# A change to a kernel

A Trainium2 kernel in raw Bass. Each change is traced through the code before it is run; then its result is given, and at the end why.

## The inputs

From the reference program:

~~~python
D_MODEL = 1024
BATCH = 1
SEQ = 256
DEPTH = 1
MEM_LEN = 256
D_MIX = D_MODEL
HEAD_DIM = 64
NSA_HEADS = 8
NSA_KV_GROUPS = 2
NSA_HPG = NSA_HEADS // NSA_KV_GROUPS
CMP_BLOCK = 32
CMP_STRIDE = 16
SLC_BLOCK = 64
SLC_TOPK = 16
WINDOW = 512
Q_BLOCK = 128
RWKV_HEADS = 8
RWKV_DIM = RWKV_HEADS * HEAD_DIM
DECAY_LORA = 64
ICLR_LORA = 64
GATE_LORA = 128
GN_EPS = HEAD_DIM * 1e-5
X_HEADS = 4
X_HEAD_DIM = D_MODEL // X_HEADS
N_EXPERTS = 32
TOP_K = 4
D_EXPERT = D_MODEL
SWIGLU_LIMIT = 7.0
SWIGLU_ALPHA = 1.702
MOE_ROW_BLOCK = 256
RMS_EPS = 1e-6
NEG_INF = -1e30
BIG = 1e9
NSA_SPLITS = (NSA_HEADS * HEAD_DIM,) + (NSA_KV_GROUPS * HEAD_DIM,) * 6 + (NSA_HEADS * 3,)
RWKV_SPLITS = (RWKV_DIM, RWKV_DIM, RWKV_DIM, DECAY_LORA, ICLR_LORA, GATE_LORA)
NSA_PROJ = sum(NSA_SPLITS)
RWKV_PROJ = sum(RWKV_SPLITS)
P_TOTAL = NSA_PROJ + RWKV_PROJ
kernel_name = "nsa_rwkv7_hybrid_moe_block"
~~~

The reference program's inputs, by name, type and shape:

~~~text
x: float32 [1, 256, 1024]
mem: float32 [1, 256, 1024]
norm_mix_g: float32 [1, 1024]
w_in: float32 [1, 1024, 3096]
q_norm_g: float32 [1, 64]
k_cmp_norm_g: float32 [1, 64]
k_slc_norm_g: float32 [1, 64]
k_win_norm_g: float32 [1, 64]
cmp_pe_k: float32 [1, 32, 64]
cmp_pe_v: float32 [1, 32, 64]
cmp_k_w1: float32 [1, 2048, 64]
cmp_k_w2: float32 [1, 64, 64]
cmp_v_w1: float32 [1, 2048, 64]
cmp_v_w2: float32 [1, 64, 64]
rwkv_mu: float32 [1, 1792]
rwkv_w0: float32 [1, 512]
rwkv_w_up: float32 [1, 64, 512]
rwkv_a0: float32 [1, 512]
rwkv_a_up: float32 [1, 64, 512]
rwkv_g_up: float32 [1, 128, 512]
rwkv_k_k: float32 [1, 512]
rwkv_k_a: float32 [1, 512]
rwkv_r_k: float32 [1, 8, 64]
rwkv_ln_w: float32 [1, 512]
rwkv_ln_b: float32 [1, 512]
w_out: float32 [1, 1024, 1024]
norm_x_g: float32 [1, 1024]
norm_mem_g: float32 [1, 1024]
xq_w: float32 [1, 1024, 1024]
xk_w: float32 [1, 1024, 1024]
xv_w: float32 [1, 1024, 1024]
xq_norm_g: float32 [1, 256]
xk_norm_g: float32 [1, 256]
xo_w: float32 [1, 1024, 1024]
norm_ffn_g: float32 [1, 1024]
router_w: float32 [1, 1024, 32]
router_b: float32 [1, 32]
mlp1_w: float32 [1, 32, 1024, 2048]
mlp1_b: float32 [1, 32, 2048]
mlp2_w: float32 [1, 32, 1024, 1024]
mlp2_b: float32 [1, 32, 1024]
~~~

## The kernel

This version passes the check below. Parts that the changes do not touch are left out, as marked.

~~~python
from contextlib import ExitStack
import numpy as np
import concourse.bass as bass
from concourse import mybir
P = 128
F32 = mybir.dt.float32
I32 = mybir.dt.int32
ALU = mybir.AluOpType
ACT = mybir.ActivationFunctionType
AX = mybir.AxisListType.X
T = 256
TT = T // P
# ... lines 13 to 18 left out
CMP, STRIDE = 32, 16
NCMP = T // STRIDE - CMP // STRIDE + 1
X_H, X_HD = 4, 256
NE, TOPK = 32, 4
# ... lines 23 to 25 left out
ITEMS = NE + EXTRA
# ... lines 27 to 29 left out
PIECE = 4096
PIECES = 24576 // PIECE
W1_PIECES = 8192 // PIECE
# ... lines 33 to 57 left out
for _name, _rows in VROWS:
    VCOL[_name] = sum(r for n, r in VROWS[:len(VCOL)])
NV = sum(r for _, r in VROWS)
# ... lines 61 to 72 left out
def build(nc, a, out):
    ctx = ExitStack()
    with ctx:
        sems = {}
        def sem(name):
            if name not in sems:
                sems[name] = ctx.enter_context(nc.semaphore(name))
            return sems[name]
# ... lines 81 to 95 left out
        before = sb("before", P)
# ... lines 97 to 149 left out
        kswT, vsw = view(hn, 1024, 2, T), view(hn, 1536, 2, TT, P)
        ksT, kwT, vs, vw = kswT[:, 0], kswT[:, 1], vsw[:, 0], vsw[:, 1]
        kcT = view(onT[:, :, :].rearrange("p a b -> p (a b)"), 0, 4, P)
        nsq = view(onT[:, :, :].rearrange("p a b -> p (a b)"), 512, 2, T)
        orf = orT[:, :, :].rearrange("p a b -> p (a b)")
        XC = view(orf, 0, 2, CMP // 2, NSA_G, NCMP)
        nrs = view(orf, 512, 2, T)
        S2 = view(qx, 0, 2, 4, T)
        PT = view(hnT[:, :, :].rearrange("p a b -> p (a b)"), 0, 2, 2, 4, P)
        memT = view(ox, 0, KD, T)
        qxT = view(qx, 0, KD, T)
        oxT = view(qx, 0, KD, T)
        vxm = view(vx, 0, TT, D)
        xg = view(hn, 0, KD, T)
        xss = view(mixT[:, :, :].rearrange("p a b -> p (a b)"), 0, KD, T)
        mss = view(qx, 0, KD, T)
        xs = view(hn, 0, 4, MEM)
        xpt = view(hn, 1024, 2, 2, T)
        h = view(hnT[:, :, :].rearrange("p a b -> p (a b)"), 0, TT, D)
        hf = xv[:, VPAD:]
        xgT, actv, actT = view(hf, 0, KD, PAIR), view(hf, 1024, 512), view(hf, 1536, 4, P)
        gl, ll, sg = (view(early, 256 * i, 256) for i in range(3))
        selg, sel = view(early, 768, TT, P), view(early, 1024, TT, PAIR)
        selgT = [view(early, 1280 + 256 * par, TT, P) for par in range(2)]
        gate4, gateT = view(early, 1536, TT, 4, NE), view(early, 1536, TT, P)
        yb = view(early, 1792, 512)
        bias1, bias2 = view(early, 2304, 512), view(early, 1792, 512)
        kf = early[:, 2816:3648]
        lw, left = (view(kf, 72 * i, TT, NE + 8 - TOPK) for i in range(2))
        le = view(kf, 192, TT, NE)
        chosen = view(kf, 256, TT, NE)
        gsm, best = view(kf, 384, TT, NE), view(kf, 448, TT, 8)
        extra, upto, off = (view(kf, 512 + NE * i, NE) for i in range(3))
        top = view(kf, 640, TT)
        made, held, held_again = view(early, 0, EXTRA, NE), view(hf, 1024, EXTRA, NE), view(early, 512, EXTRA, NE)
        blk_of, exp_of, it4 = (view(kf, 704 + EXTRA * i, EXTRA) for i in range(3))
        tabf = view(kf, 768, 64)
        iotas = sb("iotas", P)
        of_expert = sb("of_expert", ICOLS)
        hot = sb("hot", SLOTS)
        ident32 = sb("ident32", NE)
        reve = sb("reve", NE)
        aheads = [(view(ox, 0, 2048), mixT[:, :, :].rearrange("p a b -> p (a b)")), (view(vx, 0, 2048), kxT[:, :, :].rearrange("p a b -> p (a b)")),
# ... lines 193 to 198 stand in the diff
            return wsl[:, (j % WSLOTS) * 2048:(j % WSLOTS + 1) * 2048]
        slot_values = wsl[:, (WSLOTS - 1) * 2048:]
        def wjob(j):
            return slot(j).rearrange("p (k n) -> p k n", k=8)
        INV = [("D2", "DT", "D", "B2", None), ("D2T", "D", "DT", "B3", "PP"), ("F1", "DT", None, None, "B5"),
               ("D4", "B3", "B2", "B6", None), ("D4T", "B2", "B3", "B7", "B1"), ("Q1", "PP", "B5", "B4", None),
               ("F8T", "B6", "B7", None, "B2"), ("Q2", "B1", "B4", "B3", None), ("P8", "B2", "B3", "PP", None),
               ("P8T", "PP", None, "B5", None), ("T1", "E1T", "PP", None, "B6"), ("M1", "B5", "B6", "B7", None),
               ("M1T", "B7", None, "B2", None), ("T2", "E2T", "B7", None, "B3"), ("M2", "B2", "B3", "PP", None)]
        COPIED = [name for name, _, _, dst, plus in INV if plus is None]
        TAKEN = [name for name, _, _, dst, plus in INV if dst and plus]
        ADDED = [name for name, _, _, dst, plus in INV if plus]
        NEEDS = {"D4": ["D2", "D2T"], "D4T": ["D2", "D2T"], "Q1": ["F2T", "F1"], "F8T": ["D4", "D4T"],
                 "Q2": ["F4T", "Q1"], "P8": ["F8T", "Q2"], "P8T": ["P8"], "T1": ["P8"], "M1": ["P8T", "T1"],
                 "M1T": ["M1"], "T2": ["M1"], "M2": ["M1T", "T2"]}
        BUF = {"D": GM[:, 0], "DT": DT3[:, 0], "E1T": DT3[:, 1], "E2T": DT3[:, 2],
               "B1": B1, "B2": B2, "B3": B3, "B4": B4, "B5": B5, "B6": B6, "B7": B7, "PP": PP}
        def inv_done(name, half=1):
            if name in COPIED:
                return "inv_copied", 2 * COPIED.index(name) + half + 1
            if name in TAKEN:
                return "inv_taken", 2 * TAKEN.index(name) + half + 1
            name = {"F2T": "D2T", "F4T": "D4T"}.get(name, name)
            return "inv_added", 2 * ADDED.index(name) + half + 1
        def matrix(q, tt, p):
            return 8 * q + 4 * tt + p
        units = [(tt, j) for tt in range(TT) for j in range(4)]
        ORDER = [('xk', 0), ('cmpin',), ('xk', 1), ('kxn', 0), ('xkn', 0), ('tok', 0), ('parts', 0), ('xkn', 1),
                 ('kxn', 1), ('xk', 2), ('parts', 1), ('g3',), ('xk', 3), ('xkn', 2), ('inv', 0), ('kxn', 2),
                 ('inv', 1), ('xkn', 3), ('cmp',), ('cmph',), ('xv', 0), ('score', 0), ('score', 1), ('cmpout',),
                 ('kcn',), ('exp', 0), ('exp', 1), ('xv', 1), ('gates',), ('coef', 0), ('cmpsc',), ('xv', 2),
                 ('turnp', 0), ('turnc', 0), ('coef', 1), ('inv', 2), ('tok', 3), ('inv', 3), ('kxn', 3), ('pv', 0),
                 ('turnp', 1), ('turnc', 1), ('inv', 4), ('score', 2), ('inv', 5), ('xv', 3), ('inv', 6), ('exp', 2),
                 ('score', 3), ('inv', 7), ('exp', 3), ('coef', 2), ('pv', 1), ('akv',), ('inv', 8), ('turnp', 2),
                 ('coef', 3), ('score', 4), ('turnp', 3), ('exp', 4), ('inv', 9), ('exp', 5), ('score', 5), ('pv', 2),
                 ('pv', 3), ('inv', 10), ('coef', 4), ('coef', 5), ('xv', 4), ('inv', 11), ('turnp', 4), ('tok', 1),
                 ('inv', 12), ('inv', 13), ('turnp', 5), ('score', 6), ('exp', 6), ('pv', 4), ('score', 7),
                 ('inv', 14), ('exp', 7), ('xv', 5), ('coef', 6), ('z',), ('coef', 7), ('tok', 2), ('qt',), ('pv', 5),
                 ('chunk', 0), ('xv', 6), ('chunk', 1), ('turnp', 6), ('y', 0), ('pv', 6), ('turnp', 7), ('chunk', 2),
                 ('pv', 7), ('chunk', 3), ('ymean', 0), ('y', 1), ('xv', 7), ('ymean', 1), ('yvar', 0), ('yvar', 1)]
        CROSS = [('project', 0), ('project', 1), ('norm', 0), ('score', 0), ('score', 1), ('prob', 0), ('project', 2),
                 ('prob', 1), ('norm', 1), ('project', 3), ('norm', 2), ('turn', 0), ('turn', 1), ('score', 2),
# ... lines 241 to 248 left out
        def ready(eng, *name):
            bank, number = tiles[name]
            eng.wait_ge(sem("tile_ready"), number + 1)
            return bank
        @block.tensor
        def _(pe):
            owners = {}
            def tile(*name, freed, bank=None):
                n = sum(1 for other in tiles if other[0] != "o")
                if bank is None:
                    bank = n % 7
                if bank in owners:
                    own, value = owners[bank]
                    pe.wait_ge(sem(own), value)
                owners[bank] = freed
                tiles[name] = (bank, n)
                return psum[:, bank, :]
# ... lines 266 to 286 left out
            def keep_busy(times):
                for _ in range(times):
# ... lines 289 to 340 left out
            for b in range(4):
                for k in range(KD):
                    for par in range(2):
                        mm = pe.matmul(t[64 * par:64 * par + 64, b * P:(b + 1) * P], w[:, k, 64 * b:64 * b + 64],
                                       hnT[:, k, par:T:2], start=k == 0, stop=k == KD - 1)
# ... lines 346 to 460 left out
            def inv_step(s):
                name, lhs, rhs, _, _ = INV[s]
# ... lines 463 to 469 left out
                for n in range(8):
                    for h in range(2):
                        r = slice(64 * h, 64 * h + 64)
                        for o in range(2):
                            moving = identc[r, :] if rhs is None else BUF[rhs][r, 8 * o + n, :]
# ... lines 475 to 641 left out
            def pv_step(u):
# ... lines 643 to 646 left out
                if j == 0:
                    out_tile[0] = tile("o", tt, freed=("on", tt + 1), bank=7)
# ... lines 649 to 685 left out
            def crossed_sum(last):
                pe.wait_ge(sem("part_squares" if last else "squares_added"), 8)
                if not last:
                    tile("ss", "crossed", freed=("token_rs", 6))
                t = psum[:, tiles["ss", "crossed"][0], :]
                for tt in range(TT):
                    for c in range(2 if last else 1):
                        part = sq[1][:, c] if last else sqs[:, 0]
                        mm = pe.matmul(t[:, NE * tt:NE * tt + NE], part[:, tt * P:(tt + 1) * P], ones[:, 0:NE],
                                       start=not last and tt == 0, stop=last and c == 1, skip_group_check=True)
                if last:
                    mm.then_inc(sem("tile_ready"), 1)
            pe.wait_ge(sem("on"), 2)
# ... lines 699 to 757 left out
                    pe.wait_ge(sem("on"), 2)
# ... lines 759 to 779 left out
            def turn_rows(half):
                pe.wait_ge(sem("h_added"), 2 * half + 6)
                for tt in range(TT):
                    t = tile("rows", tt, half, freed=("h_rows", 2 * half + tt + 1))
                    for k in range(4):
                        mm = pe.transpose(t[:, k * P:(k + 1) * P], hT[:, 4 * half + k, tt * P:(tt + 1) * P], ident[:, :])
                    mm.then_inc(sem("tile_ready"), 1)
            for j in range(4):
                if j == 0:
                    tile("xout", 0, freed=("h_added", 5), bank=7)
                    xout_part(3).then_inc(sem("tile_ready"), 1)
                    continue
                loaded(J_XO[j])
                t = tile("xout", j, freed=("h_added", j + 5))
                project(t, wjob(J_XO[j]), oxT).then_inc(sem("tile_ready"), 1)
                if j >= 1:
                    router_step(j - 1)
            turn_rows(0)
            crossed_sum(False)
            router_step(3)
            crossed_sum(True)
            pe.wait_ge(sem("logits_T"), 1)
            t = tile("logits", freed=("chosen", 1))
            for tt in range(TT):
                mm = pe.matmul(t[:, tt * NE:(tt + 1) * NE], logT[:, tt * P:(tt + 1) * P], ident32[:, :],
                               start=True, stop=True)
            mm.then_inc(sem("tile_ready"), 1)
            turn_rows(1)
            keep_busy(6)
            pe.wait_ge(sem("chosen"), 1)
            t = tile("places", freed=("places", 1))
            pe.matmul(t[:, 0:2 * NE], before[:, :], chosen[:, :, :], start=True, stop=False, skip_group_check=True)
            pe.matmul(t[:, NE:2 * NE], ones[:, :], chosen[:, 0, :], start=False, stop=True, skip_group_check=True) \
              .then_inc(sem("tile_ready"), 1)
            t = tile("counts", freed=("places", 2), bank=6)
            pe.matmul(t[:, 0:NE], ones[:, :], chosen[:, 0, :], start=True, stop=False)
            pe.matmul(t[:, 0:NE], ones[:, :], chosen[:, 1, :], start=False, stop=True) \
              .then_inc(sem("tile_ready"), 1)
            def gather():
                for k in range(KD):
                    for tt in range(TT):
                        mm = pe.matmul(psum[:, 4 + k // 4, k % 4 * PAIR:(k % 4 + 1) * PAIR], h[:, tt, k * P:(k + 1) * P],
                                       sel[:, tt, :], start=tt == 0, stop=tt == 1)
                    if k % 4 == 3:
                        mm.then_inc(sem("gathered"), 1)
            def scatter(par):
                for tt in range(TT):
                    for o2 in range(2):
                        r = slice(64 * o2, 64 * o2 + 64)
# ... lines 829 to 836 stand in the diff
                return pe.matmul(psum[64 * half:64 * half + 64, 4 + n, :], hot[r, :], bias1[r, :],
                                 start=not last, stop=last)
            def hidden(i, par, n, stage, ahead, last):
                for k in range(KD):
                    if stage == 0 and n == 0 and k == 4:
                        pe.wait_ge(sem("slots_in"), 2)
                    at = 8192 * n + 1024 * k
                    c = at // PIECE
                    parts = aheads[ahead] if c == 0 and ahead is not None else (None, None)
                    w = parts[k % 4 // 2]
                    if w is not None:
                        if k == 0:
                            pe.wait_ge(sem(f"ahead_in_{ahead}"), 16 if parts[1] is None else 32)
# ... lines 850 to 856 stand in the diff
                                       xgT[:, k, SLOTS * par:SLOTS * par + SLOTS],
                                       w[:, at + 512 * half:at + 512 * half + 512],
                                       start=stage == 0 and k == 0, stop=stage > 0 and k == KD - 1)
                    if 1024 * (k + 1) % PIECE == 0:
                        mm.then_inc(sem("piece_used"), 1)
                        if last and par and n and k == 3:
                            turn_act(i, 0)
                    elif stage == 0 and n == 0 and k < 2:
                        mm.then_inc(sem("quarter_used"), 1)
                    elif stage == 0 and (n, k) in ((0, 5), (1, 1)):
                        mm.then_inc(sem("half_used"), 1)
                if stage == 0:
                    pe.wait_ge(sem("hot"), 1)
                    for g in (2 * n, 2 * n + 1):
                        mm = hidden_bias(g, last=True)
                    mm.then_inc(sem("first_sums"), 1)
            def turn_act(i, n):
                pe.wait_ge(sem("swiglu"), i * 2 + 2 + n)
                pe.wait_ge(sem("act_out"), i * 2 + 1 + n)
# ... lines 876 to 882 stand in the diff
                        if m < len(late):
# ... lines 884 to 890 stand in the diff
                                           ring[:, at + 512 * o2:at + 512 * o2 + 512],
                                           start=at == 16384, stop=at == 24576 - 1024)
                        if (at + 1024) % PIECE == 0:
                            mm.then_inc(sem("piece_used"), 1)
                        elif stage == 0 and n == 0 and m == 1:
                            mm.then_inc(sem("half_used"), 1)
            def item(j, par, stage, ahead=None, last=False):
                i = j * 2 + par
                first = stage == 0
                pe.wait_ge(sem("slots_in"), 1 if first else j * 2 + 2)
                pe.wait_ge(sem("swiglu"), i * 2 + 1)
                if not first:
                    pe.wait_ge(sem("hot"), i + 1)
                    for g in range(4):
                        hidden_bias(g)
                hidden(i, par, 0, stage, ahead, last)
                pe.wait_ge(sem("gated"), i + 1)
                pe.wait_ge(sem("y_out"), i + 1)
                for tt in range(TT):
                    mm = pe.transpose(psum[:, 7, tt * P:(tt + 1) * P], selg[:, tt, :], ident[:, :])
                mm.then_inc(sem("gated_turned"), 1)
                if last and par:
                    scatter(1 - par)
                if first:
                    pe.wait_ge(sem("gate_spread"), 1)
                    for tt in range(TT):
                        mm = pe.transpose(psum[:, 6, tt * P:(tt + 1) * P],
                                          gate4[:, tt, :, :].rearrange("p a b -> p (a b)"), ident[:, :])
                    mm.then_inc(sem("gate_turned"), 1)
                hidden(i, par, 1, stage, ahead, last)
                if first:
# ... lines 922 to 932 stand in the diff
                    for g in range(4):
                        r = slice(NE * g, NE * g + NE)
                        pe.matmul(psum[:, g, :], gateT[r, g // 2, :], bias2[r, :], start=True, stop=False,
                                  skip_group_check=True)
                else:
                    scatter(1 - par)
                turn_act(i, 1)
                if par:
                    pe.wait_ge(sem("selected"), j + 2)
                    gather()
                for n in range(2):
                    second(i, n, (0, 1), stage)
            keep_busy(4)
            pe.wait_ge(sem("selected"), 1)
            pe.wait_ge(sem("h_rows"), 4)
            gather()
            pe.wait_ge(sem("bias_in"), 32)
            item(0, 0, 0)
            item(0, 1, 1)
            pe.wait_ge(sem("tabled"), 1)
            last_pair = pe.value_load(tabi[0:1, 0:1], min_val=NE // 2 - 1, max_val=(ITEMS + 1) // 2 - 1)
# ... lines 954 to 969 stand in the diff
                        pe.wait_ge(sem("y_out"), last_pair * 2 + 3 + side)
                    cols = slice(256 * side, 256 * side + 256)
                    for o2 in range(2):
                        r = slice(64 * o2, 64 * o2 + 64)
                        mm = pe.matmul(psum[:, 2 * tt + o2, cols], selgT[1][r, tt, :], yb[r, cols],
                                       start=False, stop=False, skip_group_check=True)
                        if side:
                            mm.then_inc(sem("scattered"), 1)
        def xmean(i):
            return st[:, 64 + 2 * i:66 + 2 * i]
        def xscale(i):
            return st[:, 48 + 2 * i:50 + 2 * i]
        def xback(i):
            return st[:, 56 + 2 * i:58 + 2 * i]
        def unit_stat(kind, u):
            at = 48 + 8 * kind + 4 * (u % 2)
            return st[:, at:at + 4]
        @block.vector
        def _(dve):
            counts = {}
            def link(ins, name="vector_step"):
                counts[name] = counts.get(name, 0) + 1
                ins.then_inc(sem(name), 1)
                dve.wait_ge(sem(name), counts[name])
            def stt(o, x, s, y, op0, op1):
                return dve.scalar_tensor_tensor(out=o, in0=x, scalar=s, in1=y, op0=op0, op1=op1)
            for c in range(4):
                dve.wait_ge(sem(f"first_in_{c}"), 32 if c < 3 else 16)
                ks = slice(2 * c, 2 * c + 2)
                g = vec("norm_mix_g", 2 * c, 2).unsqueeze(2)
                link(dve.tensor_tensor(xg[:, ks, :], hT[:, ks, :], bcast(g, P, 2, T), ALU.mult), "x_gained")
                dve.wait_ge(sem("norm_squares"), c + 1)
                link(dve.tensor_tensor(xss[:, 2 * c, :], xss[:, 2 * c, :], xss[:, 2 * c + 1, :], ALU.add), "norm_summed")
            dve.wait_ge(sem("rms_ready"), 1)
            for c in range(4):
                ks = slice(2 * c, 2 * c + 2)
                link(dve.tensor_tensor(hnT[:, ks, :], xg[:, ks, :], bcast(xrs.unsqueeze(1), P, 2, T), ALU.mult),
                     "normed")
            link(dve.memset(shifted[:, :, :, 0:1], 0.0))
            b = ready(dve, "job", J_LORA)
            link(dve.tensor_tensor(shifted[:, 0, :, 1:T + 1], view(psum[:, b, :], 0, 2, T),
                                   bcast(xrs.unsqueeze(1), P, 2, T), ALU.mult), "lora_taken")
# ... lines 1012 to 1016 left out
            for half in range(2):
                ks = slice(4 * half, 4 * half + 4)
                g = vec("norm_mem_g", 4 * half, 4).unsqueeze(2)
# ... lines 1020 to 1036 left out
            for half in range(2):
                ks = slice(4 * half, 4 * half + 4)
# ... lines 1039 to 1094 left out
            def cmpin_step():
                dve.wait_ge(sem("kc_copied"), 1)
                half = STRIDE // 2
                for kind in range(2):
                    kc = kcT[:, 2 * kind:2 * kind + 2, :].rearrange("p g (c m) -> p m g c", m=half)
                    for l1 in range(2):
                        pos = peT[:, kind, half * l1:half * (l1 + 1)].unsqueeze(2)
                        for g in range(NSA_G):
                            link(dve.tensor_tensor(XC[:, kind, half * l1:half * (l1 + 1), g, :],
                                                   kc[:, :, g, l1:l1 + NCMP], bcast(pos, P, half, NCMP), ALU.add),
# ... lines 1105 to 1139 left out
            def inv_step(s):
                _, _, _, dst, plus = INV[s]
                if plus is None:
# ... lines 1143 to 1301 left out
            def choose(j):
                for tt in range(TT):
                    for par in range(2):
                        ins = dve.tensor_scalar(sel[:, tt, SLOTS * par:SLOTS * par + SLOTS], iotas[:, 0:SLOTS],
                                                rank[:, tt, bass.ds(j * 2 + par, 1)], st[:, 6 + tt:7 + tt],
# ... lines 1307 to 1384 left out
            dve.sem_inc(sem("swiglu"), 1)
            dve.sem_inc(sem("gated_turned"), 1)
# ... lines 1387 to 1391 left out
            def item(j, par, first=False, last=False):
                i = j * 2 + par
                dve.wait_ge(sem("gated_turned"), i + 1)
                for tt in range(TT):
                    ins = dve.tensor_scalar(selg[:, tt, :], iotas[:, :], rank[:, tt, bass.ds(i, 1)],
                                            gate[:, tt, bass.ds(i, 1)], ALU.is_equal, ALU.mult)
                ins.then_inc(sem("gated"), 1)
                if not par and not last:
                    choose(j + 1)
                if first:
                    first_tables()
                for n in range(2):
                    if first:
                        dve.wait_ge(sem("first_sums"), n + 1)
                    else:
                        dve.wait_ge(sem("piece_used"), i * PIECES + W1_PIECES * (n + 1))
                    dve.wait_ge(sem("swiglu"), i * 2 + 1 + n)
                    dve.tensor_scalar(gl, psum[:, 4 + n, 0:256], 7.0, None, ALU.min).then_inc(sem("glu"), 1)
                    dve.tensor_scalar(ll, psum[:, 4 + n, 256:512], 7.0, -7.0, ALU.min, ALU.max) \
                       .then_inc(sem("lin"), 1)
                    dve.wait_ge(sem("lin"), i * 2 + n + 1)
                    stt(ll, ll, 1.0, gl, ALU.add, ALU.mult).then_inc(sem("glin"), 1)
                    dve.wait_ge(sem("glin"), i * 2 + n + 1)
                    dve.wait_ge(sem("sig"), i * 2 + n + 1)
                    dve.tensor_tensor(actv[:, n * 256:(n + 1) * 256], ll, sg, ALU.mult) \
                       .then_inc(sem("swiglu"), 1)
                    if n == 0:
                        dve.wait_ge(sem("gated_turned"), i + 2)
                        dve.tensor_copy(selgT[par], view(psum[:, 7, 0:256], 0, TT, P)).then_inc(sem("selgT"), 1)
                light(i + 1)
                if first:
                    second_tables()
                if par and not last:
                    fill_slots(j + 1)
            item(0, 0, first=True)
            item(0, 1)
            last_pair = dve.value_load(tabi[0:1, 0:1], min_val=NE // 2 - 1, max_val=(ITEMS + 1) // 2 - 1)
            with dve.Fori(1, last_pair) as j:
                for par in range(2):
                    item(j, par)
            for par in range(2):
                item(last_pair, par, last=True)
            for tt in range(TT):
                dve.wait_ge(sem("scattered"), last_pair * 2 + 2 + 2 * tt)
                dve.tensor_copy(h[:, tt, 0:512], psum[:, 2 * tt, :]).then_inc(sem("out_left"), 1)
        @block.scalar
        def _(act):
# ... lines 1439 to 1464 left out
            for half in range(2):
                ks = slice(4 * half, 4 * half + 4)
# ... lines 1467 to 1555 left out
            def inv_step(s):
                _, _, _, dst, plus = INV[s]
                if plus is not None:
# ... lines 1559 to 1690 left out
            for half in range(2):
                for tt in range(TT):
                    b = ready(act, "rows", tt, half)
                    link(f(h[:, tt, 512 * half:512 * half + 512], psum[:, b, :], ACT.Copy), "h_rows")
# ... lines 1695 to 1697 left out
            act.sem_inc(sem("act_out"), 1)
            act.sem_inc(sem("y_out"), 1)
            act.wait_ge(sem("gate_turned"), 1)
            f(gateT, view(psum[:, 6, 0:256], 0, TT, P), ACT.Copy).then_inc(sem("gate_taken"), 1)
            def item(i, last=False):
                def gate_half(n):
                    act.wait_ge(sem("glu"), i * 2 + n + 1)
                    f(sg, gl, ACT.Sigmoid, scale=1.702).then_inc(sem("sig"), 1)
                def take_turned(n):
                    act.wait_ge(sem("act_turned"), i * 2 + n + 1)
                    f(actT[:, 2 * n:2 * n + 2, :], view(psum[:, 6, n * 256:(n + 1) * 256], 0, 2, P),
                      ACT.Copy).then_inc(sem("act_out"), 1)
                gate_half(0)
                if last:
                    take_turned(0)
                    gate_half(1)
                else:
                    gate_half(1)
                    take_turned(0)
                take_turned(1)
                act.wait_ge(sem("piece_used"), i * PIECES + PIECES)
                for cols in ((slice(0, 256), slice(256, 512)) if last else (slice(0, 512),)):
                    f(yb[:, cols], psum[:, 7, cols], ACT.Copy).then_inc(sem("y_out"), 1)
            item(0)
            act.wait_ge(sem("tabled"), 1)
            last_item = act.value_load(tabi[0:1, 62:63], min_val=NE - 1, max_val=ITEMS)
            with act.Fori(1, last_item) as i:
                item(i)
            item(last_item, last=True)
# ... lines 1727 to 1732 left out
        def _(pool):
# ... lines 1734 to 1830 left out
            add_squares("crossed")
        @block.sync
        def _(sp):
            def job_in(j):
                if j >= WSLOTS:
                    sp.wait_ge(sem("tile_ready"), last_tile(j - WSLOTS) + 1)
                if j == J_VALUES:
                    sp.dma_start(slot_values, a["w_values"]).then_inc(sem(f"weights_in_{j % WSLOTS}"), 16)
                else:
                    sp.dma_start(slot(j), a["w_front"][j]).then_inc(sem(f"weights_in_{j % WSLOTS}"), 16)
            LAST = {J_KC: ("kc",), J_VALUES: ("values", 1), J_KEYS: ("keys",), J_Q: ("q", 0), J_Q + 1: ("q", 1),
                    J_CMP: ("cmp",)}
            def last_tile(j):
                if j in LAST:
                    return tiles[LAST[j]][1]
                if j in J_XV:
                    return tiles["xv", 2 * J_XV.index(j) + 1][1]
                for at, name in ((J_XO, "xout"), (J_XQ, "xq"), (J_OUT, "wout"), (J_XK, "xk")):
                    if j in at:
                        return tiles[name, at.index(j)][1]
                return tiles["job", j][1]
            for c in range(4):
                cols = slice(VPAD + 512 * c if c else 0, VPAD + 512 * c + 512)
                sp.dma_start(xv[:, cols], a["x_T"][:, cols]).then_inc(sem(f"first_in_{c}"), 16)
            sp.wait_ge(sem("first_in_0"), 32)
            job_in(1)
            job_in(2)
            sp.dma_start(memT, a["mem_T"]).then_inc(sem("mem_in"), 16)
            sp.dma_start(lora, a["lora"]).then_inc(sem("mem_in"), 16)
            sp.dma_start(smalls[:, :], a["smalls"]).then_inc(sem("mem_in"), 16)
            def piece(e, c, at=None, name=None):
                lo, hi = at or (PIECE * c, PIECE * (c + 1))
                sp.dma_start(ring[:, lo:hi], a["mlp_w"][bass.ds(e, 1), :, lo:hi].rearrange("e p f -> p (e f)")) \
                  .then_inc(sem(name or f"piece_in_{c}"), 16)
            def piece_ahead(n, half):
                last_use = {(0, 0): [("wout", 3), ("xv", 7)], (2, 0): [("xout", 2)], (2, 1): [("xout", 3)],
                            (3, 0): [("xout", 3)]}
                if (n, half) in ((1, 0), (5, 0)):
                    sp.wait_ge(sem("ox"), X_H)
                elif n == 4:
                    sp.wait_ge(sem("inv_copied"), 2 * len(COPIED))
                    if half:
                        sp.wait_ge(sem("pv_done"), 8)
# ... lines 1874 to 1880 stand in the diff
                job_in(j)
                if j == J_OUT[2]:
                    piece_ahead(4, 0)
                    sp.wait_ge(sem("rwkv_out"), 2)
                if j >= J_OUT[2] and left:
                    piece(0, left.pop(0))
            piece_ahead(0, 0)
            piece_ahead(0, 1)
            piece_ahead(4, 1)
            piece_ahead(1, 0)
            piece_ahead(1, 1)
            sp.dma_start(bias1, a["mlp_b1"]).then_inc(sem("bias_in"), 16)
            sp.dma_start(bias2, a["mlp_b2"]).then_inc(sem("bias_in"), 16)
            piece_ahead(5, 0)
            for n in (2, 3):
                for half in range(2):
                    piece_ahead(n, half)
            def item(i, e, which=range(PIECES)):
                for c in which:
                    sp.wait_ge(sem("piece_used"), i * PIECES + (c + 1 - PIECES))
                    piece(e, c)
            for q in range(2):
                sp.wait_ge(sem("quarter_used"), q + 1)
                piece(1, 0, at=(q * PIECE // 4, (q + 1) * PIECE // 4))
            sp.wait_ge(sem("piece_used"), 1)
            piece(1, 0, at=(PIECE // 2, PIECE))
            for c in range(1, PIECES):
                half = PIECE * c + PIECE // 2
                if c in (1, 2, 4):
                    sp.wait_ge(sem("half_used"), (1, 2, 4).index(c) + 1)
                    piece(1, c, at=(PIECE * c, half))
                sp.wait_ge(sem("piece_used"), c + 1)
# ... lines 1913 to 1930 stand in the diff
                sp.wait_ge(sem("piece_used"), before_last * PIECES + (c + 1))
                piece(e, c)
            sp.wait_ge(sem("piece_used"), before_last * PIECES + PIECES - 1)
            piece(e, PIECES - 2, at=(16384, 16384 + 2048))
            piece(e, PIECES - 2, at=(16384 + 2048, 16384 + 4096), name="late_in_0")
            sp.wait_ge(sem("piece_used"), before_last * PIECES + PIECES)
            piece(e, PIECES - 1, at=(24576 - 4096, 24576 - 2048))
            piece(e, PIECES - 1, at=(24576 - 2048, 24576 - 1024), name="late_in_1")
            piece(e, PIECES - 1, at=(24576 - 1024, 24576), name="late_in_2")
            for tt in range(TT):
                sp.wait_ge(sem("out_left"), tt + 1)
                sp.dma_start(out[0, tt * P:(tt + 1) * P, 0:512], h[:, tt, 0:512]).then_inc(sem("out_done"), 16)
            sp.wait_ge(sem("out_done"), 64)
_INS = ["x_T", "mem_T", "smalls", "lora", "w_front", "w_values", "mlp_w", "mlp_b1", "mlp_b2"]
def laid_out(inputs):
    w = np.empty((NE, P, 24576), np.float32)
    w1 = inputs["mlp1_w"][0].reshape(NE, KD, P, 2, 2, 256, 2)
    w[:, :, 0:16384].reshape(NE, P, 2, KD, 2, 2, 256)[...] = w1.transpose(0, 2, 3, 1, 4, 6, 5)
    w2 = inputs["mlp2_w"][0].reshape(NE, 2, 2, 2, P, D)
    w[:, :, 16384:].reshape(NE, P, 2, 2, 2, D)[...] = w2.transpose(0, 4, 1, 2, 3, 5)
    b1 = inputs["mlp1_b"][0].reshape(NE, 2, 2, 256, 2).transpose(1, 2, 0, 4, 3).reshape(P, 512)
    b2 = inputs["mlp2_b"][0].reshape(NE, 2, 512).transpose(1, 0, 2).reshape(64, 512)
    tiled = {name: np.ascontiguousarray(inputs[name][0].reshape(T, KD, P).transpose(2, 1, 0)) for name in ("x", "mem")}
    columns = {name: inputs[name][0].reshape(-1, P).T if rows > 1 or inputs[name][0].size == P
               else np.concatenate([inputs[name][0].reshape(HD, 1)] * 2) for name, rows in VROWS}
    pe = [inputs[name][0].reshape(CMP // 2, P).T for name in ("cmp_pe_k", "cmp_pe_v")]
    cw2 = np.concatenate([inputs["cmp_k_w2"][0], inputs["cmp_v_w2"][0]])
    rw = inputs["router_w"][0].reshape(KD, P, NE).transpose(1, 0, 2).reshape(P, KD * NE)
    rb = np.broadcast_to(inputs["router_b"][0][None, :], (P, NE))
    smalls = np.concatenate([*pe, cw2, rw, rb], axis=1)
    vectors = np.concatenate([*[columns[name] for name, _ in VROWS], np.zeros((P, VPAD - NV), np.float32)], axis=1)
    lora = np.stack([np.concatenate([inputs["rwkv_w_up"][0], inputs["rwkv_a_up"][0]]), inputs["rwkv_g_up"][0]], axis=1)
    w_in = inputs["w_in"][0].reshape(KD, P, -1).transpose(1, 0, 2)
    heads = w_in[:, :, C_Q:C_Q + 512].reshape(P, KD, NSA_G, 2, 2, HD)
    out_nsa = inputs["w_out"][0, 0:512].reshape(NSA_G, 4, HD, D).transpose(0, 2, 1, 3).reshape(P, 4, D)
    out_rwkv = inputs["w_out"][0, 512:].reshape(4, P, D).transpose(1, 0, 2)
    w_out = np.concatenate([out_nsa, out_rwkv], axis=1)
    front = np.empty((len(JOBS), P, 2048), np.float32)
    for j, (name, c) in enumerate(JOBS):
        if name == "w_in":
            w_j = w_in[:, :, c:c + 256]
        elif name == "values":
            w_values = np.concatenate([w_in[:, :, c0:c0 + n] for c0, n in ((C_VS, P), (C_VW, P), (C_GL, 24))], axis=2)
# ... lines 1974 to 1985 left out
    return {"x_T": np.concatenate([vectors, tiled["x"].reshape(P, KD * T)], axis=1), "mem_T": tiled["mem"], "smalls": smalls, "lora": lora, "w_front": front,
            "w_values": w_values.reshape(P, KD * VALUES), "mlp_w": w, "mlp_b1": b1,
# ... lines 1988 to 2003 left out
~~~

## The check

Each version is built for the chip and then run in the instruction-level simulator with its race detector on. The run must end, and the outputs must be finite and agree with the reference within bounds. A version can fail by a data race, a semaphore race, a deadlock, NaN or inf, wrong values, a read of memory that it has not written, or a refusal by the build. The simulator fills memory that was never written with NaN and refuses most reads of bytes that still belong to an earlier tile.

## Change 1, to the kernel above

~~~diff
--- before.py
+++ after.py
@@ -193,6 +193,7 @@
                   (view(wsl, 2048, 2048), view(wsl, 4096, 2048)), (view(qx, 0, 2048), view(wsl, 0, 2048)),
                   (view(spare, 0, 2048), view(spare, 2048, 2048)), (view(hn, 0, 2048), None)]
         AHEAD_AT = 10
+        COARSE = AHEAD_AT + 2 * len(aheads)
         def vec(name, i=0, n=1):
             return vecs[:, VCOL[name] + i:VCOL[name] + i + n]
         def slot(j):
@@ -829,8 +830,13 @@
                         mm = pe.matmul(psum[:, 2 * tt + o2, :], selgT[par][r, tt, :], yb[r, :],
                                        start=False, stop=False, skip_group_check=True)
                 mm.then_inc(sem("scattered"), 1)
-            def landed(i, c, stage):
-                loads = i + 1 if stage == 0 else i + (3, 2, 2, 1, 2, 1)[c]
+            def landed(i, c, stage, last):
+                at = i
+                if stage == 2 and c % 2:
+                    if not last:
+                        return
+                    at = COARSE
+                loads = i + 1 if stage == 0 else at + (3, 2, 2, 1, 2, 1)[c]
                 pe.wait_ge(sem(f"piece_in_{c}"), loads * 16)
             def hidden_bias(g, last=False):
                 n, half, r = g // 2, g % 2, slice(NE * g, NE * g + NE)
@@ -850,7 +856,7 @@
                         at = at % 2048
                     else:
                         if at % PIECE == 0 or parts[0] is not None and k == 2:
-                            landed(i, c, stage)
+                            landed(i, c, stage, last and par)
                         w = ring
                     for half in range(2):
                         mm = pe.matmul(psum[64 * half:64 * half + 64, 4 + n, :],
@@ -876,7 +882,7 @@
                 for m in (2 * n, 2 * n + 1):
                     mm = pe.transpose(psum[:, 6, m * P:(m + 1) * P], actv[:, m * P:(m + 1) * P], ident[:, :])
                 mm.then_inc(sem("act_turned"), 1)
-            def second(i, n, sides, stage, late=()):
+            def second(i, n, sides, stage, last=False, late=()):
                 pe.wait_ge(sem("act_out"), i * 2 + 2 + n)
                 for q in sides:
                     for m in range(2):
@@ -884,7 +890,7 @@
                             pe.wait_ge(sem(late[m]), 16)
                         at = 16384 + 4096 * n + 2048 * q + 1024 * m
                         if at % PIECE == 0:
-                            landed(i, at // PIECE, stage)
+                            landed(i, at // PIECE, stage, last)
                         for o2 in range(2):
                             mm = pe.matmul(psum[64 * o2:64 * o2 + 64, 7, :],
                                            actT[:, 2 * n + m, 64 * q:64 * q + 64],
@@ -922,11 +928,11 @@
                     pe.wait_ge(sem("gate_taken"), 1)
                 pe.wait_ge(sem("selgT"), i + 1)
                 if last and par:
-                    second(i, 0, (0,), stage)
+                    second(i, 0, (0,), stage, True)
                     turn_act(i, 1)
-                    second(i, 0, (1,), stage, late=("late_in_0",))
-                    second(i, 1, (0,), stage)
-                    second(i, 1, (1,), stage, late=("late_in_1", "late_in_2"))
+                    second(i, 0, (1,), stage, True, late=("late_in_0",))
+                    second(i, 1, (0,), stage, True)
+                    second(i, 1, (1,), stage, True, late=("late_in_1", "late_in_2"))
                     return
                 turn_act(i, 0)
                 if first:
@@ -954,16 +960,16 @@
             with pe.Fori(1, AHEAD_AT // 2) as j:
                 for par in range(2):
                     item(j, par, 1)
-            for a in range(len(aheads)):
-                item((AHEAD_AT + a) // 2, a % 2, 1, ahead=a)
-                for bank in range(4) if a == len(aheads) - 1 else ():
+            for a in range(2 * len(aheads)):
+                item((AHEAD_AT + a) // 2, a % 2, 1, ahead=None if a % 2 else a // 2)
+                for bank in range(4) if a == 2 * len(aheads) - 1 else ():
                     pe.matmul(psum[:, bank, :], ident[:, :], h[:, bank // 2, bank % 2 * 512:bank % 2 * 512 + 512],
                               start=False, stop=False, skip_group_check=True)
-            with pe.Fori((AHEAD_AT + len(aheads)) // 2, last_pair) as j:
+            with pe.Fori(COARSE // 2, last_pair) as j:
                 for par in range(2):
-                    item(j, par, 1)
+                    item(j, par, 2)
             for par in range(2):
-                item(last_pair, par, 1, last=True)
+                item(last_pair, par, 2, last=True)
             for tt in range(TT):
                 for side in range(2):
                     if tt == 0:
@@ -1874,7 +1880,7 @@
                 elif (n, half) in last_use:
                     sp.wait_ge(sem("tile_ready"), max(tiles[use][1] for use in last_use[n, half]) + 1)
                 lo = 2048 * half
-                sp.dma_start(aheads[n][half], a["mlp_w"][AHEAD_AT + n, :, lo:lo + 2048]) \
+                sp.dma_start(aheads[n][half], a["mlp_w"][AHEAD_AT + 2 * n, :, lo:lo + 2048]) \
                   .then_inc(sem(f"ahead_in_{n}"), 16)
             left = list(range(PIECES))
             for j in range(WSLOTS, len(JOBS)):
@@ -1913,18 +1919,26 @@
                 piece(1, c, at=(half if c in (1, 2, 4) else PIECE * c, PIECE * (c + 1)))
             with sp.Fori(2, AHEAD_AT) as i:
                 item(i, i)
-            for i in range(AHEAD_AT, AHEAD_AT + 5):
+            for n in range(len(aheads)):
+                i = AHEAD_AT + 2 * n
+                if aheads[n][1] is None:
+                    sp.wait_ge(sem("piece_used"), (i - 1) * PIECES + 1)
+                    piece(i, 0, at=(PIECE // 2, PIECE))
+                else:
+                    sp.sem_inc(sem("piece_in_0"), 16)
                 item(i, i, range(1, PIECES))
-            sp.sem_inc(sem("piece_in_0"), 16 * 5)
-            piece(AHEAD_AT + 5, 0, at=(PIECE // 2, PIECE))
-            item(AHEAD_AT + 5, AHEAD_AT + 5, range(1, PIECES))
-            with sp.Fori(AHEAD_AT + 6, NE - 2) as i:
-                item(i, i)
+                item(i + 1, i + 1)
+            def coarse_item(i, e):
+                for c in range(0, PIECES, 2):
+                    sp.wait_ge(sem("piece_used"), i * PIECES + (c + 2 - PIECES))
+                    piece(e, c, at=(PIECE * c, PIECE * (c + 2)))
+            with sp.Fori(COARSE, NE - 2) as i:
+                coarse_item(i, i)
             sp.wait_ge(sem("tabled"), 1)
             last_item = sp.value_load(tabi[0:1, 62:63], min_val=NE - 1, max_val=ITEMS)
             with sp.Fori(NE - 2, last_item) as i:
                 e = sp.value_load(tabi[0:1, bass.ds(i + 1, 1)], min_val=0, max_val=NE - 1)
-                item(i, e)
+                coarse_item(i, e)
             e = sp.value_load(tabi[0:1, bass.ds(last_item + 1, 1)], min_val=0, max_val=NE - 1)
             before_last = sp.value_load(tabi[0:1, 61:62], min_val=NE - 2, max_val=ITEMS - 1)
             for c in range(PIECES - 2):
~~~

### Trace

1. Hunks in order.
 - `COARSE = AHEAD_AT + 2 * len(aheads)`: new constant.
 - `landed` takes `last`, and for stage 2 skips odd `piece_in_c`, or waits on them at a count based on `COARSE`.
 - `hidden` passes `last and par`; `second` gains `last`.
 - The final item passes `True`.
 - PE runs 12 items, not 6, with ahead buffers on even ones; later items run with stage 2.
 - `piece_ahead` loads expert `AHEAD_AT + 2 * n`.
 - SP: `sem_inc` on `piece_in_0` moves into the ahead loop, odd items load fully, and later items load two pieces per DMA into `ring`.

2. Constants. The list shows two `aheads` pairs per printed row: ox/mixT, vx/kxT, wsl/wsl, qx/wsl, spare/spare, hn/None. That is 6 entries, so `COARSE` is 22. `PIECES` is 6 and `W1_PIECES` is 2. PE's `Fori(11, last_pair)` has `last_pair` at least 15, and SP's `Fori(22, 30)` is not empty.

3. Do the counts on `piece_in_0` still reach what PE asks for? Item 0 gives 1 load; item 1 gives 3 (two quarters and a half), so 4 = 1+3. Items 2 to 9 bring it to 12 loads, which is 9+3. Items 10 to 19 then add one each: a `sem_inc` on even items, a DMA on odd ones, total 22. Item 20 adds the half piece: 23 = 20+3, matching `landed(20, 0, 1)` at k=2. Item 21 gives 24. The totals agree.

4. Do the other counts agree? For c=1, items up to 21 give 23 loads; coarse items add none; the last item's single `piece(e, 1)` makes 24 = `COARSE`+2. For c=3 and c=5 the last item makes 23 = 22+1. Even c keeps one increment per item, so `at = i` holds. Does the skip of odd c leave bytes unguarded? The coarse DMA covers `PIECE * c` to `PIECE * (c + 2)` and signals `piece_in_{c}`, which PE awaits at even c before it reads either half. The full 16 means all data landed, so the odd half is covered.

5. Can a coarse DMA overwrite bytes still being read? It waits for `i * PIECES + (c + 2 - PIECES)`. For i=22, c=0 that is 128 = 21*6+2, both pieces of item 21 used. For c=4 it is 132, the whole item. PE still increments `piece_used` six times per item, so this closes. The par 0 item of the last pair receives `last and par` = False and takes the coarse form, and SP's loop over `last_item` loads it in that form.

6. Ahead items. a=0 gives item(5, 0, ahead=0), a=1 item(5, 1, None), a=10 item(10, 0, ahead=5), a=11 item(10, 1, None). Expert 10+2n matches item 10+2n. The ahead semaphore waits are 32, or 16 for hn, with two or one loads of 16. The buffers are now kept until item 20; the printed expert phase writes none of them. The left-out lines cannot be examined.

7. The moved increment: is it ordered against the waits on the same semaphore? Old order: the items 10 to 14 were issued first, each piece waiting on `piece_used`; the last such wait, i=14 and c=5, needs 84, so PE had finished item 13 and so had long passed item 9's wait on `piece_in_0`. Only then came `sem_inc(sem("piece_in_0"), 16 * 5)`.

8. New order, by hand. SP's loop ends with `item(9, 9)`. Its c=0 waits for `piece_used` >= 49 and issues the DMA that takes `piece_in_0` from 176 to 192. Its c=5 waits for 54, meaning PE finished item 8, and issues piece 5. The next instruction for n=0 is `sp.sem_inc(sem("piece_in_0"), 16)`, since `aheads[0][1]` is not None. No wait stands between.

9. PE's item 9 asks `landed(9, 0, 1)`: 9+3 = 12 loads, so `piece_in_0` >= 192. Has anything SP waited on shown that this wait is over, or that the item 9 DMA landed? 54 counts item 8's last piece; item 9's first use would be 55, and SP does not wait for it until piece 1..5 of item 10, whose first wait is 10*6+2-6 = 56, after the increment. So the increment of 16 can arrive while the count is still 176 plus a partial DMA.

10. Can queue order help? SP's increment is on the sequencer and does not wait for DMA completion. The Trainium skill's DMA page says a semaphore shared between several increments in flight can be filled before the data lands. Here 176+16 = 192 meets PE's wait with item 9's piece 0 wholly unlanded. PE would then read `ring[:, 0:4096]` holding expert 8's weights or a half-written mix.

11. Does timing usually hide it? The item 9 piece 0 DMA is issued five pieces before the increment, so in a likely run it lands first and values are right. Nothing orders it, however, and a check on semaphore ordering does not depend on the arrival time. The same shape repeats at n=1 to 4: item 11's piece 0 load precedes an unguarded `sem_inc` for item 12, and so on up to item 18. For n=5 the line `sp.wait_ge(sem("piece_used"), (i - 1) * PIECES + 1)` is 115, item 19's piece 0 used, so that branch is guarded.

12. Remaining places. The calls `second(i, n, (0, 1), stage)` fit the new signature, `late` is passed by keyword, and the wider DMA is a contiguous row slice of 8192 floats ending at 24576 for c=4, in bounds. No wait is left without its increments, and each load in SP's item loops waits only for pieces of the item before it, so a deadlock does not follow.

13. Weighing. Counts, bounds and buffers close. The one fault is the `sem_inc` on `piece_in_0` at n=0 to 4, unordered against the pending DMA increment and PE's wait for that load (192 at n=0). It is present on every schedule as an ordering fault; stale weights would follow only on some. The forecast is a semaphore race, met first at item 9's wait; a data race on `ring` is its consequence.

Verdict before the run: it fails with a semaphore race (chance of passing: 7 in 100).

### Result

The version failed with a semaphore race.

~~~text
SemaphoreRace: PE (I-2584) waits for semaphore $191 piece_in_0 >= 192, which can be met by SP (I-6515) (incremented it to 192) and also by SP (I-6556) (incremented it to 208): on hardware the wait may pass after either.
~~~

## Trying a fix

Steps 8 to 10 found it: PE's wait for `piece_in_0` >= 192 is item 9's, SP's 192 is its load, and SP's 208 is the `sem_inc` at n=0. The existing wait for `piece_used` (55 at n=0) must guard both branches, mending n=1 to 4 also.

~~~diff
--- before.py
+++ after.py
@@ -1922,6 +1922,6 @@
             for n in range(len(aheads)):
                 i = AHEAD_AT + 2 * n
+                sp.wait_ge(sem("piece_used"), (i - 1) * PIECES + 1)
                 if aheads[n][1] is None:
-                    sp.wait_ge(sem("piece_used"), (i - 1) * PIECES + 1)
                     piece(i, 0, at=(PIECE // 2, PIECE))
                 else:
~~~

PE raises `piece_used` to 55 only after passing item 9's wait for 192, so the increment to 208 comes after it; 67, 79, 91 and 103 do the same for items 11, 13, 15 and 17. No deadlock is added, since item 10's piece 1 waits for 56 anyway. The totals stay unchanged. The remaining risk is a hidden fault in the coarse loads or in left-out lines that touch the longer-held ahead buffers. Chance of passing: 88 in 100.

The patched version passed the check.

The pass confirms that waiting for 55, 67, 79, 91 and 103 before the increments clears the reported race and exposes no second fault; the patched version was not run on a chip. It cures the fault and keeps the whole change. SP gives up no overlap in its loads, since its next wait, 56 at n=0 and 12 more at each later n, is already stricter. No run tested n=1 to 4 alone.

## Why change 1 failed

For a wait for at least a count, an increment that it did not count but that could stand in for one that it counted must be ordered after the wait or after the increments that it counted. The `sem_inc` to 208 was ordered after neither. Before the change, SP's wait for 84, past item 13, gave that order.

A chip could be harmed: the early increment can pass PE while the piece is in flight, and the DMA page reports stale reads in the like case of two DMAs in flight that share one semaphore.

The trace in hindsight. Steps 8 to 10 decided it and hold. Recounting gives 49 and 54 for SP's first and last waits in item 9, 56 for the next, 84 in the old order, 115 for n=5, and 128 and 132 for the coarse loads. The failing result confirms n=0; n=1 to 4, in step 11, rest on the same code, but the message names only the first. The `ring` consequence of step 13 was not reported. Step 6 rested partly on left-out lines for the ahead buffers; the patched version keeps the same buffers and passes.

To carry over. When a manual `sem_inc` that stands in for a skipped load moves closer to real DMA increments on the same semaphore, find the wait that proves either that the consumer has passed its previous threshold or that the increments which that threshold counts have all arrived. Matching totals prove neither.
